# Ordering of the input square sums on the scalar engine and of the per-group value copies on GpSimd in a fused two-block transformer kernel

A Trainium2 kernel in raw Bass, reviewed for correctness before it was run.

## The reference

~~~python
import jax, jax.numpy as jnp
from jax import lax
import numpy as np
D_MODEL = 2048
BATCH = 1
SEQ = 256
DEPTH = 1
CHUNK = 64
H_A = 8
DK_A = 128
DV_A = 128
D_A = H_A * DK_A
H_B = 8
DH_B = 128
D_B = H_B * DH_B
N_PAST_CHUNKS = 8
BAND = N_PAST_CHUNKS + 1
REL_FUTURE = CHUNK - 1
REL_PAST = 2 * CHUNK - 1
N_REL = REL_FUTURE + REL_PAST + 1
D_FF = -(-8 * D_MODEL // (3 * 256)) * 256
N_IN = 4 * D_A + 3 * D_B + 2 * D_MODEL
EPS = 1e-6
def rms_norm(x, gain):
    xf = x.astype(jnp.float32)
    y = xf * lax.rsqrt(jnp.mean(xf * xf, axis=-1, keepdims=True) + EPS)
    return (y * gain.astype(jnp.float32)).astype(x.dtype)
def hgrn_lower_bounds(lb_logits):
    p = jax.nn.softmax(lb_logits.astype(jnp.float32), axis=0)
    return jnp.cumsum(p, axis=0)[:DEPTH]
def hgrn2_mixer(q, f_logit, i, g, lb, out_gain):
    B, T, _ = q.shape
    n_chunks = T // CHUNK
    f32 = jnp.float32
    lbf = lb.astype(f32)
    f = lbf + (1.0 - lbf) * jax.nn.sigmoid(f_logit.astype(f32))
    log_f = jnp.log(f)
    k = 1.0 - f
    qs = jax.nn.silu(q.astype(f32))
    def to_chunks(t, dh):
        return t.reshape(B, n_chunks, CHUNK, H_A, dh).transpose(1, 0, 3, 2, 4)
    qc, kc, lfc = to_chunks(qs, DK_A), to_chunks(k, DK_A), to_chunks(log_f, DK_A)
    vc = to_chunks(i.astype(f32), DV_A)
    causal = jnp.tril(jnp.ones((CHUNK, CHUNK), dtype=bool))[:, :, None]
    def step(S, inp):
        qj, kj, lfj, vj = inp
        b = jnp.cumsum(lfj, axis=2)
        o_inter = jnp.einsum('bhtk,bhkv->bhtv', qj * jnp.exp(b), S)
        rel = jnp.where(causal, b[:, :, :, None, :] - b[:, :, None, :, :], -jnp.inf)
        decay = jnp.exp(rel)
        scores = jnp.einsum('bhtk,bhsk,bhtsk->bhts', qj, kj, decay)
        o_intra = jnp.einsum('bhts,bhsv->bhtv', scores, vj)
        b_last = b[:, :, -1:, :]
        S_new = jnp.exp(b_last[:, :, 0, :, None]) * S + jnp.einsum(
            'bhsk,bhsv->bhkv', kj * jnp.exp(b_last - b), vj)
        return S_new, o_inter + o_intra
    S0 = jnp.zeros((B, H_A, DK_A, DV_A), f32)
    _, o = lax.scan(step, S0, (qc, kc, lfc, vc))
    o = o.transpose(1, 0, 3, 2, 4).reshape(B, T, H_A, DV_A)
    o = o * lax.rsqrt(jnp.mean(o * o, axis=-1, keepdims=True) + EPS)
    o = o.reshape(B, T, D_A) * out_gain.astype(f32)
    o = o * jax.nn.silu(g.astype(f32))
    return o.astype(q.dtype)
def head_rms_norm(t, gain):
    tf = t.astype(jnp.float32)
    y = tf * lax.rsqrt(jnp.mean(tf * tf, axis=-1, keepdims=True) + EPS)
    return y * gain.astype(jnp.float32)
def chunked_relpos_attention(q, k, v, q_gain, k_gain, rel_bias):
    B, T, _ = q.shape
    n_chunks = T // CHUNK
    def heads(t):
        return t.reshape(B, n_chunks, CHUNK, H_B, DH_B).transpose(0, 3, 1, 2, 4)
    qh = head_rms_norm(heads(q), q_gain)
    kh = head_rms_norm(heads(k), k_gain)
    vh = heads(v).astype(jnp.float32)
    pad = ((0, 0), (0, 0), (N_PAST_CHUNKS, 0), (0, 0), (0, 0))
    band_idx = jnp.arange(n_chunks)[:, None] + jnp.arange(BAND)[None, :]
    k_band = jnp.pad(kh, pad)[:, :, band_idx].reshape(B, H_B, n_chunks, BAND * CHUNK, DH_B)
    v_band = jnp.pad(vh, pad)[:, :, band_idx].reshape(B, H_B, n_chunks, BAND * CHUNK, DH_B)
    q_pos = jnp.arange(n_chunks)[:, None] * CHUNK + jnp.arange(CHUNK)[None, :]
    k_chunk = band_idx - N_PAST_CHUNKS
    k_pos = (k_chunk[:, :, None] * CHUNK + jnp.arange(CHUNK)[None, None, :]).reshape(
        n_chunks, BAND * CHUNK)
    valid = k_pos >= 0
    dist = q_pos[:, :, None] - k_pos[:, None, :]
    rel_idx = jnp.clip(dist, -REL_FUTURE, REL_PAST) + REL_FUTURE
    bias = rel_bias.astype(jnp.float32)[:, rel_idx]
    scale = DH_B ** -0.5
    scores = jnp.einsum('bhnqd,bhnkd->bhnqk', qh, k_band) * scale + bias[None]
    scores = jnp.where(valid[None, None, :, None, :], scores, -jnp.inf)
    p = jax.nn.softmax(scores, axis=-1)
    o = jnp.einsum('bhnqk,bhnkd->bhnqd', p, v_band)
    return o.transpose(0, 2, 3, 1, 4).reshape(B, T, D_B).astype(q.dtype)
def first_inputs(seed: int = 0) -> dict:
    key = jax.random.key(seed)
    ks = jax.random.split(key, 16)
    f32 = jnp.float32
    def nrm(k, shape, scale):
        return jax.random.normal(k, shape, f32) * scale
    return {
        "x": nrm(ks[0], (BATCH, SEQ, D_MODEL), 1.0),
        "w_in": nrm(ks[1], (DEPTH, D_MODEL, N_IN), D_MODEL ** -0.5),
        "b_gate": nrm(ks[2], (DEPTH, 2 * D_MODEL), 0.02),
        "norm_mix": 1.0 + nrm(ks[3], (DEPTH, D_MODEL), 0.02),
        "norm_ffn": 1.0 + nrm(ks[4], (DEPTH, D_MODEL), 0.02),
        "hgrn_lb_logits": nrm(ks[5], (DEPTH + 1, D_A), 0.5),
        "hgrn_out_gain": 1.0 + nrm(ks[6], (DEPTH, D_A), 0.02),
        "q_gain": 1.0 + nrm(ks[7], (DEPTH, DH_B), 0.02),
        "k_gain": 1.0 + nrm(ks[8], (DEPTH, DH_B), 0.02),
        "rel_bias": nrm(ks[9], (DEPTH, H_B, N_REL), 0.1),
        "w_proj_a": nrm(ks[10], (DEPTH, D_A, D_MODEL), D_A ** -0.5),
        "w_proj_b": nrm(ks[11], (DEPTH, D_B, D_MODEL), D_B ** -0.5),
        "w_out": nrm(ks[12], (DEPTH, D_MODEL, D_MODEL), D_MODEL ** -0.5),
        "w_ffn_in": nrm(ks[13], (DEPTH, D_MODEL, 2 * D_FF), D_MODEL ** -0.5),
        "w_ffn_out": nrm(ks[14], (DEPTH, D_FF, D_MODEL), D_FF ** -0.5),
    }
def first_block(x, w_in, b_gate, norm_mix, norm_ffn, hgrn_lb_logits, hgrn_out_gain,
              q_gain, k_gain, rel_bias, w_proj_a, w_proj_b, w_out, w_ffn_in, w_ffn_out):
    lower_bounds = hgrn_lower_bounds(hgrn_lb_logits)
    split_pts = [D_A, 2 * D_A, 3 * D_A, 4 * D_A,
                 4 * D_A + D_B, 4 * D_A + 2 * D_B, 4 * D_A + 3 * D_B]
    for l in range(DEPTH):
        h = rms_norm(x, norm_mix[l])
        proj = jnp.einsum('btd,dn->btn', h, w_in[l])
        q_a, f_a, i_a, g_a, q_b, k_b, v_b, gate_logits = jnp.split(proj, split_pts, axis=-1)
        gates = jax.nn.sigmoid((gate_logits + b_gate[l]).astype(jnp.float32)).astype(x.dtype)
        gate_a, gate_b = jnp.split(gates, 2, axis=-1)
        y_a = hgrn2_mixer(q_a, f_a, i_a, g_a, lower_bounds[l], hgrn_out_gain[l])
        y_b = chunked_relpos_attention(q_b, k_b, v_b, q_gain[l], k_gain[l], rel_bias[l])
        merged = (gate_a * jnp.einsum('btc,cd->btd', y_a, w_proj_a[l])
                  + gate_b * jnp.einsum('btc,cd->btd', y_b, w_proj_b[l]))
        x = x + jnp.einsum('btd,de->bte', merged, w_out[l])
        h = rms_norm(x, norm_ffn[l])
        gate_up = jnp.einsum('btd,df->btf', h, w_ffn_in[l])
        ff_gate, ff_up = jnp.split(gate_up, 2, axis=-1)
        x = x + jnp.einsum('btf,fd->btd', jax.nn.silu(ff_gate) * ff_up, w_ffn_out[l])
    return x
N_MIXERS = 3
EXPAND = 2
D_INNER = EXPAND * D_MODEL
CHUNK_2 = 128
A_GROUPS = 8
A_GROUP_DIM = D_INNER // A_GROUPS
B_GROUPS = 8
B_GROUP_DIM = D_INNER // B_GROUPS
POOL_WINDOWS = (2, 4, 8, 16)
C_GROUPS = len(POOL_WINDOWS)
C_GROUP_DIM = D_INNER // C_GROUPS
def _layers_of_kind(kind):
    return len(range(kind, DEPTH, N_MIXERS))
def rmsnorm(x, g):
    xf = x.astype(jnp.float32)
    y = xf * lax.rsqrt(jnp.mean(xf * xf, axis=-1, keepdims=True) + EPS)
    return (y * g.astype(jnp.float32)).astype(x.dtype)
def gmlp_mixer(h, w_in, v_gain, w_s, b_s):
    bsz, seq, _ = h.shape
    z = h @ w_in
    u, v, gate = jnp.split(z, 3, axis=-1)
    u = jax.nn.gelu(u)
    v = rmsnorm(jax.nn.gelu(v), v_gain)
    vc = v.reshape(bsz, seq // CHUNK_2, CHUNK_2, A_GROUPS, A_GROUP_DIM)
    sv = jnp.einsum('gpq,bnqgc->bnpgc', w_s, vc) + b_s.T[None, None, :, :, None]
    y = u * sv.reshape(bsz, seq, D_INNER)
    return y, gate
def fourier_mixer(h, w_in, w_mix):
    bsz, seq, _ = h.shape
    z = h @ w_in
    xb, gate = jnp.split(z, 2, axis=-1)
    xg = xb.reshape(bsz, seq, B_GROUPS, B_GROUP_DIM).astype(jnp.float32)
    f = jnp.fft.fft2(xg, axes=(1, 3), norm="ortho").real.astype(xb.dtype)
    y = jnp.einsum('bsgc,gcd->bsgd', f, w_mix).reshape(bsz, seq, D_INNER)
    return y, gate
def pool_mixer(h, w_in, w_mix, scale):
    bsz, seq, _ = h.shape
    z = h @ w_in
    xc, gate = jnp.split(z, 2, axis=-1)
    xg = xc.reshape(bsz, seq, C_GROUPS, C_GROUP_DIM)
    t = jnp.arange(seq)
    pooled = []
    for gi, w in enumerate(POOL_WINDOWS):
        xi = xg[:, :, gi, :].astype(jnp.float32)
        csum = jnp.pad(lax.cumsum(xi, axis=1), ((0, 0), (1, 0), (0, 0)))
        lo = jnp.clip(t - w // 2, 0, seq - 1)
        hi = jnp.clip(t + w - 1 - w // 2, 0, seq - 1)
        wsum = jnp.take(csum, hi + 1, axis=1) - jnp.take(csum, lo, axis=1)
        cnt = (hi - lo + 1).astype(jnp.float32)[None, :, None]
        pooled.append(wsum / cnt - xi)
    p = jnp.stack(pooled, axis=2).astype(xc.dtype)
    y = jnp.einsum('bsgc,gcd->bsgd', p, w_mix).reshape(bsz, seq, D_INNER) * scale
    return y, gate
def second_inputs(seed: int = 0) -> dict:
    key = jax.random.key(seed)
    ks = jax.random.split(key, 20)
    na, nb, nc = _layers_of_kind(0), _layers_of_kind(1), _layers_of_kind(2)
    f32 = jnp.float32
    nrm = lambda k, shape, s: jax.random.normal(k, shape, f32) * s
    din = D_MODEL ** -0.5
    dout = D_INNER ** -0.5
    return {
        "x": jax.random.normal(ks[0], (BATCH, SEQ, D_MODEL), f32),
        "a_norm": 1.0 + nrm(ks[1], (na, D_MODEL), 0.05),
        "a_w_in": nrm(ks[2], (na, D_MODEL, 3 * D_INNER), din),
        "a_v_gain": 1.0 + nrm(ks[3], (na, D_INNER), 0.05),
        "a_w_s": nrm(ks[4], (na, A_GROUPS, CHUNK_2, CHUNK_2), 0.5 * CHUNK_2 ** -0.5),
        "a_b_s": 1.0 + nrm(ks[5], (na, A_GROUPS, CHUNK_2), 0.1),
        "a_w_out": nrm(ks[6], (na, D_INNER, D_MODEL), dout),
        "b_norm": 1.0 + nrm(ks[7], (nb, D_MODEL), 0.05),
        "b_w_in": nrm(ks[8], (nb, D_MODEL, 2 * D_INNER), din),
        "b_w_mix": nrm(ks[9], (nb, B_GROUPS, B_GROUP_DIM, B_GROUP_DIM), B_GROUP_DIM ** -0.5),
        "b_w_out": nrm(ks[10], (nb, D_INNER, D_MODEL), dout),
        "c_norm": 1.0 + nrm(ks[11], (nc, D_MODEL), 0.05),
        "c_w_in": nrm(ks[12], (nc, D_MODEL, 2 * D_INNER), din),
        "c_w_mix": nrm(ks[13], (nc, C_GROUPS, C_GROUP_DIM, C_GROUP_DIM), C_GROUP_DIM ** -0.5),
        "c_scale": 1.0 + nrm(ks[14], (nc, D_INNER), 0.1),
        "c_w_out": nrm(ks[15], (nc, D_INNER, D_MODEL), dout),
        "final_norm": 1.0 + nrm(ks[16], (D_MODEL,), 0.05),
    }
def second_block(x, a_norm, a_w_in, a_v_gain, a_w_s, a_b_s, a_w_out,
              b_norm, b_w_in, b_w_mix, b_w_out,
              c_norm, c_w_in, c_w_mix, c_scale, c_w_out, final_norm):
    for i in range(DEPTH):
        kind, j = i % N_MIXERS, i // N_MIXERS
        if kind == 0:
            h = rmsnorm(x, a_norm[j])
            y, gate = gmlp_mixer(h, a_w_in[j], a_v_gain[j], a_w_s[j], a_b_s[j])
            w_out = a_w_out[j]
        elif kind == 1:
            h = rmsnorm(x, b_norm[j])
            y, gate = fourier_mixer(h, b_w_in[j], b_w_mix[j])
            w_out = b_w_out[j]
        else:
            h = rmsnorm(x, c_norm[j])
            y, gate = pool_mixer(h, c_w_in[j], c_w_mix[j], c_scale[j])
            w_out = c_w_out[j]
        x = x + (y * jax.nn.silu(gate)) @ w_out
    return rmsnorm(x, final_norm)
def setup_inputs(seed=0):
    out = dict(first_inputs(seed))
    for name, value in second_inputs(seed + 1).items():
        if name != "x":
            out[name + "_2"] = value
    return out
def reference(
    x, w_in, b_gate, norm_mix, norm_ffn, hgrn_lb_logits, hgrn_out_gain, q_gain, k_gain,
    rel_bias, w_proj_a, w_proj_b, w_out, w_ffn_in, w_ffn_out, a_norm_2, a_w_in_2, a_v_gain_2,
    a_w_s_2, a_b_s_2, a_w_out_2, b_norm_2, b_w_in_2, b_w_mix_2, b_w_out_2, c_norm_2, c_w_in_2,
    c_w_mix_2, c_scale_2, c_w_out_2, final_norm_2,
):
    x = first_block(
        x, w_in, b_gate, norm_mix, norm_ffn, hgrn_lb_logits, hgrn_out_gain, q_gain, k_gain,
        rel_bias, w_proj_a, w_proj_b, w_out, w_ffn_in, w_ffn_out,
    )
    return second_block(
        x, a_norm_2, a_w_in_2, a_v_gain_2, a_w_s_2, a_b_s_2, a_w_out_2, b_norm_2, b_w_in_2,
        b_w_mix_2, b_w_out_2, c_norm_2, c_w_in_2, c_w_mix_2, c_scale_2, c_w_out_2, final_norm_2,
    )
_drawn_inputs = setup_inputs
def setup_inputs(seed=0):
    import zlib
    import numpy as np
    out = dict(_drawn_inputs(seed))
    spreads = {}
    factors = {'b_gate': 8.0,
     'norm_mix': 5.113,
     'norm_ffn': 15.246,
     'hgrn_lb_logits': 2.679,
     'hgrn_out_gain': 7.382,
     'q_gain': 8.0,
     'k_gain': 8.0,
     'rel_bias': 22.373,
     'a_v_gain_2': 59.624,
     'a_norm_2': 8.0,
     'a_b_s_2': 8.0}
    for name, (base, spread) in spreads.items():
        noise = np.random.default_rng([zlib.crc32(name.encode()), seed]).standard_normal(out[name].shape)
        drawn = base * np.exp(spread * noise) if base else spread * noise
        out[name] = __import__('jax').numpy.asarray(drawn.astype(out[name].dtype))
    for name, factor in factors.items():
        out[name] = (out[name] * factor).astype(out[name].dtype)
    return out
~~~

## The kernel before

This version failed with a data race:

~~~text
RaceCondition: Single-core race (core 0)
WRITE(wide_80) without proper synchronization with prior op WRITE(wide_80) which is Activation instruction #16, but this WRITE is only synchronized with Activation instructions through #14.
Prior Instruction I-2297 : ACT Activation out=[dt.float32@wide_80_set:[[2048, 128], [1, 1024]], dt.float32@small_98_set+16:[[64, 128], [1, 1]]] in=[dt.float32@x_tok_54_set:[[4096, 128], [1, 1024]], 0, 1, 0] func=ActivationFunctionType.Square 
Current Instruction I-2314 : ACT Activation out=[dt.float32@wide_80_set:[[2048, 128], [1, 1024]], dt.float32@small_98_set+17:[[64, 128], [1, 1]]] in=[dt.float32@x_tok_54_set+1024:[[4096, 128], [1, 1024]], 0, 1, 0] func=ActivationFunctionType.Square 
~~~

Parts that the change does not touch are left out, as marked.

~~~python
from contextlib import ExitStack
import concourse.bass as bass
from concourse import mybir
ALU = mybir.AluOpType
ACT = mybir.ActivationFunctionType
F32 = mybir.dt.float32
F32R = mybir.dt.float32r
AX_X = mybir.AxisListType.X
P = 128
T = 256
TB = T // P
D = 2048
DT = D // P
H = 8
DH = 128
DM = H * DH
CHUNK = 64
N_REL = 191
REL_FUTURE = CHUNK - 1
FF = 5632
FT = FF // P
E2 = 4096
ET = E2 // P
G = 8
EPS = 1e-6
NEG = -3.0e38
LN_MIN = 2.0 ** -64
NB = 512
UK = 2
RING = 4
LEVELS = 8
MASKED = 7
EXT = 384
WARM = 8
# ... lines 35 to 55 left out
def build(nc, x, w_in, b_gate, norm_mix, norm_ffn, lb_logits, out_gain, q_gain, k_gain, rel_bias,
# ... lines 57 to 59 left out
    with ctx:
# ... lines 61 to 77 left out
        a_lo = new("a_lo", [DT, T], F32R)
        x_tok = new("x_tok", [TB, D])
        gain_fin = at("gain_fin", [1, D], a_at)
        shared = top[0]
        top[0] += 88 * 1024
        KB = 1024
# ... lines 84 to 111 left out
        wide = new("wide", [LEVELS, T])
        wide4 = wide[:].rearrange("p a t -> p (a t)")
        silu_g = wide4[:, 0:TB * NB].rearrange("p (b n) -> p b n", b=TB)
        ff_tok = wide4[:, TB * NB:2 * TB * NB].rearrange("p (b n) -> p b n", b=TB)
        ws_raw = at("ws_raw", [G, P], wide_at + 4 * KB)
        scan_at = top[0]
# ... lines 118 to 149 left out
        mpos = small[:, 42:44]
        ssx2 = small[:, 16:20].rearrange("p (b c) -> p b c", b=TB)
        r_tok = small[:, 44:46]
        pick = small[:, 46:46 + 2 * H - 1]
        r_x = at("r_x", [1, T], total_at)
        gp = ctx.enter_context(nc.psum_tensor("gp", [P, 2, 2, NB], F32))
        mx = ctx.enter_context(nc.psum_tensor("mx", [P, 4, NB], F32))
        turn_a, turn_b = mx[:, 2:4].rearrange("p a n -> p (a n)"), mx[:, 2:4].rearrange("p a (c t) -> p (a c) t", c=2)
        ext = nc.dram_tensor("ext", [H, EXT], F32, kind="Internal").ap()
        hankel = nc.dram_tensor("hankel", [H, P, T], F32, kind="Internal").ap()
        def sem(name):
            return ctx.enter_context(nc.semaphore(name))
# ... lines 162 to 182 left out
        gain_mix_in = sem("gain_mix_in")
        x_squared = sem("x_squared")
        x_summed = sem("x_summed")
        x_rooted = sem("x_rooted")
# ... lines 187 to 196 left out
        lb_max = sem("lb_max")
        sums = sem("sums")
        sums2 = sem("sums2")
        rstd_ready = sem("rstd_ready")
        evac_v = sem("evac_v")
        sig_ready = sem("sig_ready")
        silu_ready = sem("silu_ready")
        pre_ready = sem("pre_ready")
        ln_ready = sem("ln_ready")
        z_ready = sem("z_ready")
        e_ready = sem("e_ready")
        qk_ready = sem("qk_ready")
        prod_done = sem("prod_done")
        p_ready = sem("p_ready")
        cross_copied = sem("cross_copied")
        v_ready = sem("v_ready")
        head_ready = sem("head_ready")
        pv_done = sem("pv_done")
        o_copied = sem("o_copied")
        sq_ready = sem("sq_ready")
        ms_done = sem("ms_done")
        factors_ready = sem("factors_ready")
        factors_spread = sem("factors_spread")
        factors_used = sem("factors_used")
        qk_normed = sem("qk_normed")
        hank_in = sem("hank_in")
        s_done = sem("s_done")
        max_done = sem("max_done")
        exp_done = sem("exp_done")
        pn_ready = sem("pn_ready")
        pt_done = sem("pt_done")
        pt_copied = sem("pt_copied")
        ws_in = sem("ws_in")
        bs_in = sem("bs_in")
        ws_turned = sem("ws_turned")
        ws_ready = sem("ws_ready")
        sv_done = sem("sv_done")
        sv_used = sem("sv_used")
        v_one_in = sem("v_one_in")
        mixer_ready = sem("mixer_ready")
        gain_in = sem("gain_in")
        fin_squared = sem("fin_squared")
        rows_a = sem("rows_a")
        rows_v = sem("rows_v")
        out_done = sem("out_done")
        a_op, ff_op, y_op = (a_hi, a_lo), (ff_hi, ff_lo), (y_hi, y_lo)
        ya_op, m_op = (ya_hi, ya_lo), (m_hi, m_lo)
        S = [
            Segment(w_in, "T", 2, D, (0, NB), 2 * NB, a_op),
            Segment(w_in, "N", 2, D, (2 * DM, 2 * DM + NB), 4 * DM, a_op),
            Segment(w_in, "T", 3, D, (3 * DM, 3 * DM + NB), 2 * NB, a_op),
            Segment(w_in, "T", 4, D, (7 * DM, 7 * DM + NB), 2 * NB, a_op),
            Segment(w_proj_a, "T", 2, DM, (0, NB), 2 * NB, ya_op),
            Segment(w_proj_b, "T", 2, DM, (0, NB), 2 * NB, a_op),
            Segment(w_out, "N", 2, D, (0, NB), 2 * NB, m_op),
            Segment(w_ffn_in, "N", FF // NB, D, (0, FF), NB, a_op),
            Segment(w_ffn_out, "N", 2, FF, (0, NB), 2 * NB, ff_op),
            Segment(a_w_in, "N", 4, D, (E2, E2 + NB), 2 * NB, a_op),
            Segment(a_w_in, "N", G, D, (0, 2 * E2), NB, a_op),
            Segment(a_w_out, "N", 2, E2, (0, NB), 2 * NB, y_op),
        ]
        QF, IV, GQK, GATES, PROJ_A, PROJ_B, OUT, FFN_IN, FFN_OUT, V_IN, UG_IN, Y_OUT = range(len(S))
        unit0, block0 = [0], [0]
        for s in S:
            unit0.append(unit0[-1] + s.steps * s.pair)
            block0.append(block0[-1] + s.steps * 2)
        OPS = {QF: DT, PROJ_A: H, PROJ_B: H, OUT: DT, FFN_IN: DT, FFN_OUT: FT, V_IN: DT, Y_OUT: ET}
        ALONE = (QF, FFN_IN, FFN_OUT, V_IN, Y_OUT)
        op0, hi0, n, n_hi = {}, {}, 0, 0
        for k in range(len(S)):
            op0[k], hi0[k] = n, n_hi
            n += OPS.get(k, 0)
            n_hi += 0 if k in ALONE else OPS.get(k, 0)
        TURN_H2, TURN_FF, TURN_H3, TURN_Y = 0, 4, 4 + S[FFN_IN].steps, 8 + S[FFN_IN].steps
        def freed(k, i):
            return i + (block0[k] // 2 + 1)
        def after(k, i, units):
            return i * S[k].pair + (unit0[k] + units)
        block = ctx.enter_context(nc.Block())
        @block.sync
        def _(sp):
            def load_x(q):
                cols = slice(q * NB, (q + 1) * NB)
                for b in range(TB):
                    sp.dma_start(x_tok[:, b, cols], x[b * P:(b + 1) * P, cols]).then_inc(x_in[q], 16)
            load_x(0)
            def load(k, i):
                s = S[k]
                for j in range(s.pair):
                    if (k, i) == (0, 0) and j in (2, 4):
                        load_x(j // 2)
                        if j == 4:
                            load_x(3)
                    if (k, i) != (0, 0) or j >= RING:
                        sp.wait_ge(lo_ready, after(k, i, j + 1 - RING))
                    u = j % s.units
                    c = s.first[j // s.units]
                    src = s.w[u * UK * P:(u + 1) * UK * P, bass.ds(i * s.stride + c, NB)]
                    sp.dma_start(raw[:, j % RING], src.rearrange("(k p) n -> p k n", p=P)).then_inc(
                        raw_in[j % RING], 16)
            load(0, 0)
            with sp.Fori(1, S[0].steps) as i:
                load(0, i)
            for k in range(1, len(S)):
                with sp.Fori(0, S[k].steps) as i:
                    load(k, i)
            for c in range(2):
                half = slice(c * D // 2, (c + 1) * D // 2)
                for b, rows in ((1, rows_v), (0, rows_a)):
                    sp.wait_ge(rows, c + 1)
                    sp.dma_start(out[b * P:(b + 1) * P, half], x_tok[:, b, half]).then_inc(out_done, 16)
            sp.wait_ge(out_done, 16 * 2 * TB)
        @block.gpsimd
        def _(pool):
            own = Chain(pool, gp_self)
            own.link(pool.memset(ident[:], 0.0))
            own.link(pool.memset(flip[:], 0.0))
            pool.affine_select(out=ident[:], in_=ident[:], compare_op=ALU.not_equal, fill=1.0, base=0,
                               pattern=[[-1, P]], channel_multiplier=1).then_inc(consts, 1)
            pool.affine_select(out=flip[:], in_=flip[:], compare_op=ALU.not_equal, fill=1.0,
                               base=1 - P, pattern=[[1, P]], channel_multiplier=1).then_inc(consts, 1)
            rows = [(0, 16, norm_ffn, 16), (0, 32, a_norm, 16), (0, 48, b_gate, 32),
                    (0, 80, a_v_gain, 32), (1, 0, lb_logits, 16), (1, 16, out_gain, 8), (1, 24, q_gain, 1),
                    (1, 25, k_gain, 1)]
            for which, r, src, n in rows:
                pool.dma_start(vec_rows[r:r + n, which], src.rearrange("(r n) -> r n", n=P)).then_inc(vec_in, 16)
            pool.dma_start(p_t[0:H, REL_FUTURE + 1:REL_FUTURE + 1 + N_REL], rel_bias).then_inc(rel_in, 16)
            own.link(pool.memset(masks[:], 0.0))
            pool.affine_select(out=masks[:, 0], in_=masks[:, 0], compare_op=ALU.not_equal, fill=1.0,
                               base=0, pattern=[[-1, P]], channel_multiplier=1).then_inc(consts, 1)
            for l in range(MASKED - 1):
                w = 1 << l
                half = masks[:, 1 + l].rearrange("p (b h j) -> p b h j", h=2, j=w)[:, :, 1, :]
                own.link(pool.memset(half, 1.0))
                own.link(pool.affine_select(out=half, in_=half, compare_op=ALU.is_ge, fill=0.0, base=0,
                                            pattern=[[-2 * w, P // (2 * w)], [0, w]], channel_multiplier=1))
                pool.affine_select(out=half, in_=half, compare_op=ALU.is_ge, fill=0.0, base=w - 1,
                                   pattern=[[2 * w, P // (2 * w)], [0, w]],
                                   channel_multiplier=-1).then_inc(consts, 1)
            pool.wait_ge(ext_made, 1)
            pool.dma_start(ext, ext_sb).then_inc(ext_out, 16)
            pool.wait_ge(ext_out, 16)
            pool.dma_start(hankel, bass.AP(ext.tensor, 0, [[EXT, H], [1, P], [1, T]])).then_inc(hankel_out, 16)
            def weigh(h, buf):
                pool.wait_ge(e_ready, h + 1)
                pool.tensor_copy(key_head[buf][:], keys[:, bass.ds(h, 1)].rearrange("p a t -> p (a t)")).then_inc(head_ready, 1)
                for l in range(LEVELS):
                    w = 1 << l
                    two = decay[buf][:, l].rearrange("p (b h j) -> p b h j", h=2, j=w)
                    qh = q_a[:, bass.ds(h, 1)].rearrange("p a (b h j) -> p (a b) h j", h=2, j=w)
                    kh = keys[:, bass.ds(h, 1)].rearrange("p a (b h j) -> p (a b) h j", h=2, j=w)
                    pool.tensor_tensor(two[:, :, 1, :], two[:, :, 1, :], qh[:, :, 1, :], ALU.mult)
                    last = pool.tensor_tensor(two[:, :, 0, :], two[:, :, 0, :], kh[:, :, 0, :], ALU.mult)
                last.then_inc(qk_ready, 1)
            def head_values(h, which):
                pool.wait_ge(pv_done, h + (H * which + 1))
                pool.tensor_copy(v_head[:], val[:, which, :, bass.ds(h * DH, DH)]).then_inc(v_ready, 1)
            pool.wait_ge(pre_ready, 2)
            weigh(0, 0)
            pool.wait_ge(bank_free[1], 1 + block0[IV] // 2 + 1)
            head_values(0, 0)
            with pool.Fori(0, H // 2 - 1) as i:
                weigh(i * 2 + 1, 1)
                head_values(i * 2 + 1, 0)
                weigh(i * 2 + 2, 0)
                head_values(i * 2 + 2, 0)
            weigh(H - 1, 1)
            head_values(H - 1, 0)
            pool.wait_ge(sig_ready, 3)
            pool.tensor_tensor(keys[:], keys[:], g_a[:, 0], ALU.mult).then_inc(silu_ready, 1)
            pool.wait_ge(prod_done, 3 * H + 1)
            pool.wait_ge(hankel_out, 16)
            with pool.Fori(0, H) as h:
                pool.wait_ge(s_done, h + 1)
                pool.dma_start(hank[:], hankel[bass.ds(h, 1)].rearrange("a p t -> p (a t)")).then_inc(hank_in, 16)
                pool.wait_ge(qk_normed, 1)
                pool.tensor_copy(q_head[:], g_a[:, 1, bass.ds(h, 1)].rearrange("p a t -> p (a t)")).then_inc(head_ready, 1)
                head_values(h, 1)
            pool.wait_ge(op_ready, op0[V_IN] + DT)
            pool.dma_start(ws_raw[:], a_w_s.rearrange("g p q -> p g q")).then_inc(ws_in, 16)
            pool.dma_start(bs_all[:].rearrange("p g n -> p (g n)"), a_b_s.partition_broadcast(P)).then_inc(bs_in, 16)
            with pool.Fori(0, G) as g:
                pool.wait_ge(sv_done, g + 1)
                pool.tensor_copy(v_one[:], v_g[:, bass.ds(g, 1)].rearrange("p a b n -> p (a b) n")).then_inc(v_one_in, 1)
            pool.wait_ge(unit_used, unit0[Y_OUT])
            pool.dma_start(gain_fin[:, 0], final_norm.partition_broadcast(P)).then_inc(gain_in, 16)
        @block.scalar
        def _(act):
            own = Chain(act, act_self)
            def split(slot, use, used):
                act.wait_ge(raw_in[slot], use)
                if used is not None:
                    act.wait_ge(unit_used, used)
                act.activation(w_hi[:, slot], raw[:, slot], ACT.Copy).then_inc(hi_ready, 1)
            def step(k, i, evac, last=False, mid=None):
                s = S[k]
                for j in range(s.pair):
                    if not (last and j >= s.pair - RING):
                        n = unit0[k] + RING + j
                        split(j % RING, i * (16 * s.pair // RING) + 16 * (n // RING + 1),
                              after(k, i, j + 1))
                    if j % s.units == s.units - 1:
                        b = j // s.units
                        act.wait_ge(unit_used, after(k, i, j + 1))
                        evac(i, b)
                    if mid is not None:
                        mid(i, j)
            def run(k, evac, per=0, final=False, mid=None, begin=0, end=None):
                steps = (S[k].steps if end is None else end) - final
                if steps - begin == 1:
                    step(k, begin, evac, mid=mid)
                else:
                    with act.Fori(begin, steps) as i:
                        own.enter(i - begin if begin else i, per)
                        step(k, i, evac, mid=mid)
                        own.leave(steps - begin)
                if final:
                    step(k, steps, evac, last=True, mid=mid)
            def none(i, b):
                pass
            act.dma_start(vec_rows[0:DT, 0], norm_mix.rearrange("(r n) -> r n", n=P)).then_inc(gain_mix_in, 16)
            act.wait_ge(warm, 1)
            act.activation(small[:, 62:63], eps_c, ACT.Copy)
            act.wait_ge(vec_ready, 1)
            def x_hi(g):
                act.wait_ge(turned, g + 1)
                for m in (2 * g, 2 * g + 1):
                    ins = act.activation(a_hi[:, m], mx[:, g % 4, (m % 2) * T:(m % 2 + 1) * T], ACT.Copy, scale=col(GAIN_MIX + m))
                ins.then_inc(turned_out, 1)
            for g in range(0, RING, 2):
                x_hi(g)
                x_hi(g + 1)
                split(g, 16, None)
                split(g + 1, 16, None)
            act.sem_inc(o_copied, 1)
            act.sem_inc(exp_done, 1)
            def rms(dst, src, dim):
                return act.activation(dst, src, ACT.Sqrt, scale=1.0 / dim, bias=eps_c[0:dst.shape[0]])
            def x_squares(c):
                half = slice(c * D // 2, (c + 1) * D // 2)
                for b in range(TB):
                    ins = act.activation(wide4[:, b * D // 2:(b + 1) * D // 2], x_tok[:, b, half], ACT.Square,
                                         accum_out=ssx2[:, b, c:c + 1])
                ins.then_inc(x_squared, 1)
            def x_root(i, j):
                if j == 0:
                    x_squares(0)
                if j < 2:
                    x_hi(2 * j + 4)
                    x_hi(2 * j + 5)
                if j == 1:
                    x_squares(1)
                if j == 2:
                    act.wait_ge(x_summed, 1)
                    rms(rx, ssx, D).then_inc(x_rooted, 1)
                if j == 5:
                    act.wait_ge(lb_max, 1)
                    act.activation(lbw[:, 2:4], lbw[:, 2:4], ACT.Exp).then_inc(lb_exp, 1)
            run(QF, none, mid=x_root, end=1)
            run(QF, none, begin=1)
            act.wait_ge(x_inverse, 1)
            def copied(k):
                for b in range(2):
                    act.wait_ge(bank_free[b], 1 + block0[k + 1] // 2)
            def decay_exp(h, buf):
                act.wait_ge(z_ready, h + 1)
                act.activation(decay[buf][:], decay[buf][:], ACT.Exp).then_inc(e_ready, 1)
            def hgrn_first(i, j):
                if j == 0:
                    copied(QF)
                    act.activation(wide[:], q_a, ACT.Sigmoid).then_inc(sig_ready, 1)
                if j == 1:
                    act.activation(f_a, f_a, ACT.Sigmoid).then_inc(sig_ready, 1)
                if j == 4:
                    act.wait_ge(pre_ready, 1)
                    act.activation(f_a, f_a, ACT.Ln).then_inc(ln_ready, 1)
                if j == 11:
                    decay_exp(0, 0)
            def val_out(i, b):
                for t in range(TB):
                    ins = act.activation(val[:, bass.ds(i, 1), t, b * NB:(b + 1) * NB].rearrange("p a n -> p (a n)"), gp[:, b, t],
                                         ACT.Copy, scale=rx[:, t:t + 1])
                ins.then_inc(bank_free[b], 1)
            run(IV, val_out, mid=hgrn_first, end=1)
            run(IV, val_out, begin=1)
            def cross_copy(h):
                act.wait_ge(prod_done, h * 3 + 4)
                act.wait_ge(pv_done, h + 1)
                act.activation(p_t[:, P:2 * P], mx[:, 3, 0:P], ACT.Copy).then_inc(cross_copied, 1)
            def hgrn(i, j):
                h, u, b = i * 2 + j // 8, j % 8, j // 8
                if u == 2 and not (isinstance(i, int) and b == 1):
                    decay_exp(h + 1, 1 - b)
                if u == 5:
                    cross_copy(h)
                if u == 7:
                    act.wait_ge(pv_done, h + 2)
                    act.activation(q_a[:, bass.ds(h, 1)].rearrange("p a t -> p (a t)"), mx[:, 3, T:2 * T], ACT.Copy).then_inc(o_copied, 1)
            run(GQK, none, mid=hgrn)
            def gate_sigmoid(i, tile0):
                for m in range(4):
                    one = gates[:, bass.ds(tile0 + m, 1)]
                    ins = act.activation(one, one, ACT.Sigmoid, bias=vec[:, 0, bass.ds(tile0 + (B_GATE + m), 1)])
                ins.then_inc(gates_ready, 1)
            def gates_before(i, half):
                act.wait_ge(bank_free[half], i + (block0[GATES] // 2 + 1))
                gate_sigmoid(i, i * 8 + (4 * half - 8))
            def squares(r):
                if r:
                    act.wait_ge(ms_done, r)
                act.activation(wide[:], (q_a, q_b, k_b)[r], ACT.Square).then_inc(sq_ready, 1)
            def hgrn_end(i, j):
                hgrn(i + 3, j)
                if j == 15:
                    copied(GQK)
                    act.wait_ge(o_copied, H + 1)
                    squares(0)
            def norms(i, j):
                if j in (3, 7):
                    squares(j // 4 + 1)
                for r in range(3):
                    if j == 4 * r + 1:
                        act.wait_ge(ms_done, r + 1)
                        rms(part[0:H], mx[0:H, 2, 0:T], DH).then_inc(rstd_ready, 1)
                if j == 0:
                    act.activation(keys[:], g_a[:, 0], ACT.Sigmoid).then_inc(sig_ready, 1)
                if j in (0, 13):
                    gates_before(i, j // 13)
                if j == 8:
                    act.wait_ge(mixer_ready, 1)
                    act.activation(ya_hi[:], q_a, ACT.Copy).then_inc(op_hi, H)
            def attention(i, j):
                h, u = (i - 2) * 4 + j // 4, j % 4
                if u == 0:
                    act.wait_ge(max_done, h + 1)
                    act.activation(p_n[:, 0:P], mx[:, 0, 0:P], ACT.Exp, bias=mneg[:, 0:1], accum_out=psum_[:, 0:1])
                    act.activation(p_n[:, P:3 * P], mx[:, 0, P:3 * P], ACT.Exp, bias=mneg[:, 1:2],
                                   accum_out=psum_[:, 1:2]).then_inc(exp_done, 1)
                if j in (1, 9):
                    gates_before(i, j // 8)
                if u == 2:
                    act.wait_ge(pt_done, h + 1)
                    act.activation(p_t[:], mx[:, 1, 0:3 * P], ACT.Copy).then_inc(pt_copied, 1)
                if u == 3:
                    act.wait_ge(pv_done, h + (H + 2))
                    act.activation(g_a[:, 1, bass.ds(h, 1)].rearrange("p a t -> p (a t)"), mx[:, 3, T:2 * T], ACT.Copy).then_inc(o_copied, 1)
            run(GATES, none, mid=hgrn_end, end=1)
            run(GATES, none, mid=norms, begin=1, end=2)
            run(GATES, none, mid=attention, begin=2)
            act.wait_ge(unit_used, unit0[PROJ_A])
            act.wait_ge(o_copied, 2 * H + 1)
            for c in range(2):
                act.activation(a_hi[:, 4 * c:4 * c + 4], q_b[:, 4 * c:4 * c + 4], ACT.Copy).then_inc(op_hi, 4)
            def last_gates(i, j):
                if j == 2:
                    for b in range(2):
                        act.wait_ge(bank_free[b], block0[GATES] // 2 + 1 + S[GATES].steps)
                    gate_sigmoid(i, i * 4 + (2 * DT - 8))
            run(PROJ_A, none, mid=last_gates)
            def merged(i, b):
                act.wait_ge(evac_v, i * 2 + (b + 1))
                act.activation(m_hi[:, bass.ds(i * 8 + 4 * b, 4)], gates[:, bass.ds(i * 8 + 4 * b, 4)], ACT.Copy).then_inc(op_hi, 4)
            run(PROJ_B, merged)
            def squared(k, i, b):
                act.wait_ge(bank_free[b], freed(k, i + 1))
                n = 2 * i + b
                for t in range(TB):
                    ins = act.activation(wide4[:, t * NB:(t + 1) * NB], x_tok[:, t, n * NB:(n + 1) * NB], ACT.Square,
                                         accum_out=ssf[:, t, n:n + 1])
                if n == 3:
                    ins.then_inc(sq_ready, 1)
            def stat_hi(n, turn, gain):
                act.wait_ge(tile_turned, turn + n + 1)
                for m in range(4):
                    ins = act.activation(a_hi[:, 4 * n + m], turn_b[:, m], ACT.Copy, scale=col(gain + 4 * n + m))
                ins.then_inc(tile_hi, 1)
            def residual(k, turn, gain):
                def evac(i, b):
                    if (i, b) != (1, 1):
                        squared(k, i, b)
                def mid(i, j):
                    units = S[k].units
                    if j % units == 1 and (i, j) != (0, 1):
                        stat_hi(2 * i + j // units - 1, turn, gain)
                return evac, mid
            def norm_root(i, j):
                if j == 4:
                    act.wait_ge(sums2, 1)
                    rms(r_tok, tot, D).then_inc(rstd_ready, 1)
            out_evac, out_hi = residual(OUT, TURN_H2, GAIN_FFN)
            run(OUT, out_evac, mid=out_hi, end=1)
            run(OUT, out_evac, mid=out_hi, begin=1)
            def ffn(i, b):
                if b == 0:
                    act.wait_ge(bank_free[1], freed(FFN_IN, i))
                    for t in range(TB):
                        ins = act.activation(silu_g[:, t], gp[:, 0, t], ACT.Silu, scale=r_tok[:, t:t + 1])
                    ins.then_inc(bank_free[0], 1)
            def ff_split(i):
                act.wait_ge(tile_turned, i + (TURN_FF + 1))
                act.activation(ff_hi[:, bass.ds(i * 4, 4)].rearrange("p a t -> p (a t)"), turn_a, ACT.Copy).then_inc(tile_hi, 1)
            def ffn_first(i, j):
                if j == 0:
                    squared(OUT, 1, 1)
                if j == 1:
                    stat_hi(3, TURN_H2, GAIN_FFN)
                norm_root(i, j)
                if j == 6:
                    act.wait_ge(scale_ready, 1)
            def ffn_mid(i, j):
                if j == 1:
                    ff_split(i - 1)
            run(FFN_IN, ffn, mid=ffn_first, end=1)
            run(FFN_IN, ffn, mid=ffn_mid, begin=1)
            fo_evac, fo_hi = residual(FFN_OUT, TURN_H3, GAIN_A)
            def fo_first(i, j):
                if j == 1:
                    ff_split(S[FFN_IN].steps - 1)
                fo_hi(i, j)
            run(FFN_OUT, fo_evac, mid=fo_first, end=1)
            run(FFN_OUT, fo_evac, mid=fo_hi, begin=1)
            def v_first(i, j):
                if j == 0:
                    squared(FFN_OUT, 1, 1)
# ... lines 621 to 627 left out
            def v_out(i, b):
# ... lines 629 to 631 left out
                for t in range(TB):
                    dst = v_g[:, bass.ds(i * 2 + b, 1), t].rearrange("p a n -> p (a n)")
                    ins = act.activation(wide4[:, t * NB:(t + 1) * NB], dst, ACT.Square,
                                         accum_out=ssv[:, t, bass.ds(i * 2 + b, 1)])
                own.link(ins)
                act.sem_inc(bank_free[b], 1)
            run(V_IN, v_out, mid=v_first, end=1)
            run(V_IN, v_out, per=6, begin=1)
            act.sem_inc(sums, 1)
            act.wait_ge(sums2, 3)
            rms(rv, tot, E2).then_inc(rstd_ready, 1)
# ... lines 643 to 665 left out
            def fin(i, b):
                for t in range(TB):
                    act.wait_ge(evac_v, 5 + 2 * (2 * i + b) + t)
                    ins = act.activation(wide4[:, t * NB:(t + 1) * NB], x_tok[:, t, (2 * i + b) * NB:(2 * i + b + 1) * NB],
                                         ACT.Square, accum_out=ssf[:, t, 2 * i + b:2 * i + b + 1])
                own.link(ins)
                act.sem_inc(fin_squared, 1)
            run(Y_OUT, fin, final=True, mid=y_last)
            act.wait_ge(sums2, 4)
            rms(rf, tot, D).then_inc(rstd_ready, 1)
            act.wait_ge(scale_ready, 3)
            for c in range(2):
                half = x_tok[:, 0, c * D // 2:(c + 1) * D // 2]
                act.activation(half, half, ACT.Copy, scale=rf[:, 0:1]).then_inc(rows_a, 1)
        @block.vector
        def _(dve):
# ... lines 682 to 724 left out
            for g in range(0, RING, 2):
# ... lines 726 to 728 left out
                split(g + 1, g + 2)
            dve.sem_inc(p_ready, 1)
            dve.sem_inc(sv_used, 1)
            dve.sem_inc(w_ready, 1)
            def scaled(dst, b, factors):
                dve.tensor_tensor(dst, gp[:, b].rearrange("p a (c t) -> p (a c) t", c=2), factors[:].broadcast_to([P, 4, T]),
                                  ALU.mult).then_inc(bank_free[b], 1)
            def channel_vectors():
# ... lines 737 to 743 left out
                own.link(dve.tensor_scalar(gq_c, vec[:, 1, Q_GAIN:Q_GAIN + 1], DH ** -0.5, None, ALU.mult))
                dve.sem_inc(vec_ready, 1)
                own.link(dve.tensor_copy(ident_r[:], ident[:, 0:H]))
                l0, l1 = vec[:, 1, LB0:LB0 + H], vec[:, 1, LB1:LB1 + H]
# ... lines 748 to 756 left out
            def x_inverse_(i, j):
# ... lines 758 to 760 left out
                if j == 1:
                    dve.wait_ge(x_squared, 2)
                    dve.tensor_reduce(ssx, ssx2, AX_X, ALU.add).then_inc(x_summed, 1)
                if j == 4:
                    channel_vectors()
# ... lines 766 to 908 left out
            def proj_b(i, b):
                ga = gates[:, bass.ds(i * 8 + 4 * b, 4)].rearrange("p (a c) t -> p a (c t)", a=2)
                gb = gates[:, bass.ds(i * 8 + (DT + 4 * b), 4)].rearrange("p (a c) t -> p a (c t)", a=2)
                own.link(dve.tensor_tensor(gb, gp[:, b], gb, ALU.mult))
                dve.sem_inc(bank_free[b], 1)
                own.link(dve.tensor_tensor(ga, ga, gb, ALU.add))
                dve.sem_inc(evac_v, 1)
                dve.wait_ge(op_hi, i * 8 + (hi0[OUT] + 4 * b + 4))
                four = bass.ds(i * 8 + 4 * b, 4)
# ... lines 918 to 929 left out
            def residual(k, turn, gain):
                def evac(i, b):
                    n = 2 * i + b
                    for t in range(TB):
                        xn = x_tok[:, t, n * NB:(n + 1) * NB]
                        ins = dve.tensor_tensor(xn, gp[:, b, t], xn, ALU.add)
                    ins.then_inc(bank_free[b], 1)
# ... lines 937 to 941 left out
            def mean_square(r):
                dve.wait_ge(sq_ready, 4 + r)
                own.link(dve.tensor_reduce(tot, ssf, AX_X, ALU.add))
                dve.sem_inc(sums2, 1)
            def token_scale(r):
                dve.wait_ge(rstd_ready, 4 + r)
# ... lines 948 to 991 left out
            run(V_IN, none, begin=1)
            dve.wait_ge(sums, 1)
            own.link(dve.tensor_reduce(tot, ssv, AX_X, ALU.add))
            dve.sem_inc(sums2, 1)
            dve.wait_ge(rstd_ready, 6)
            own.link(dve.reciprocal(rv, rv))
# ... lines 998 to 1032 left out
            def fin(i, b):
                for t in range(TB):
                    xf = x_tok[:, t, (2 * i + b) * NB:(2 * i + b + 1) * NB]
                    own.link(dve.tensor_tensor(xf, gp[:, b, t], xf, ALU.add))
                    dve.sem_inc(evac_v, 1)
                dve.sem_inc(bank_free[b], 1)
            def times_gain(n):
                dve.wait_ge(fin_squared, n + 1)
                cols = slice(n * NB, (n + 1) * NB)
                return dve.tensor_tensor(x_tok[:, :, cols], x_tok[:, :, cols], gain_fin[:, :, cols].broadcast_to([P, TB, NB]), ALU.mult)
            def fin_gain(i, j):
                if (i, j) == (0, 2):
# ... lines 1045 to 1054 left out
            own.link(dve.tensor_reduce(tot, ssf, AX_X, ALU.add))
            dve.sem_inc(sums2, 1)
            own.link(times_gain(3))
            dve.wait_ge(rstd_ready, 7)
            own.link(dve.reciprocal(rf, rf))
            dve.sem_inc(scale_ready, 1)
            for c in range(2):
                half = x_tok[:, 1, c * D // 2:(c + 1) * D // 2]
                dve.tensor_scalar(half, half, rf[:, 1:2], None, ALU.mult).then_inc(rows_v, 1)
        @block.tensor
        def _(pe):
# ... lines 1066 to 1111 left out
            def turn_in(q):
                pe.wait_ge(x_in[q], 16 * TB)
                for g in (2 * q, 2 * q + 1):
                    if g >= 4:
                        pe.wait_ge(op_ready, 2 * (g - 3))
                    for b in range(TB):
                        for m in (2 * g, 2 * g + 1):
                            ins = pe.transpose(mx[:, g % 4, (m % 2) * T + b * P:(m % 2) * T + (b + 1) * P],
                                               x_tok[:, b, m * P:(m + 1) * P], ident[:])
                    ins.then_inc(turned, 1)
            def turn_vectors():
# ... lines 1123 to 1127 left out
            for credit in (prod_done, pv_done, s_done, sv_done):
                pe.sem_inc(credit, 1)
            def x_spread_(i, j):
                if j == 0:
# ... lines 1132 to 1235 left out
            def turn_x(k, i, b, done):
                pe.wait_ge(bank_free[b], freed(k, i + 1))
                n = 2 * i + b
                turn(lambda t, m: x_tok[:, t, n * NB + m * P:n * NB + (m + 1) * P], done + 4 * n)
            def turn_ff(i):
                pe.wait_ge(bank_free[1], freed(FFN_IN, i + 1))
# ... lines 1242 to 1303 left out
def kernel(**inputs):
# ... lines 1305 to 1309 left out
    def given(name):
        a = np.ascontiguousarray(inputs[name])
        arrays[name + "_in"] = a
        return nc.dram_tensor(name + "_in", a.shape, F32, kind="ExternalInput").ap()
    one = lambda name: given(name)[0]
    out = nc.dram_tensor("result", [1, T, D], F32, kind="ExternalOutput").ap()
# ... lines 1316 to 1323 left out
~~~

## The change

The scalar engine forms the per-token sum of squares of `x` in two column halves. It uses `wide` as scratch for the squares and `accum_out` for the sums, and each activation is now chained through the engine's own semaphore before `x_squared` is raised. In the spatial-gating stage, GpSimd copies one group of `v_g` at a time into `v_one` for the tensor engine. It now starts that loop once the scalar engine has raised `sums`, which marks the whole of V_IN as evacuated.

~~~diff
--- before.py
+++ after.py
@@ -374,8 +374,9 @@
                 head_values(h, 1)
             pool.wait_ge(op_ready, op0[V_IN] + DT)
             pool.dma_start(ws_raw[:], a_w_s.rearrange("g p q -> p g q")).then_inc(ws_in, 16)
             pool.dma_start(bs_all[:].rearrange("p g n -> p (g n)"), a_b_s.partition_broadcast(P)).then_inc(bs_in, 16)
+            pool.wait_ge(sums, 1)
             with pool.Fori(0, G) as g:
                 pool.wait_ge(sv_done, g + 1)
                 pool.tensor_copy(v_one[:], v_g[:, bass.ds(g, 1)].rearrange("p a b n -> p (a b) n")).then_inc(v_one_in, 1)
             pool.wait_ge(unit_used, unit0[Y_OUT])
@@ -434,11 +435,11 @@
                 return act.activation(dst, src, ACT.Sqrt, scale=1.0 / dim, bias=eps_c[0:dst.shape[0]])
             def x_squares(c):
                 half = slice(c * D // 2, (c + 1) * D // 2)
                 for b in range(TB):
-                    ins = act.activation(wide4[:, b * D // 2:(b + 1) * D // 2], x_tok[:, b, half], ACT.Square,
-                                         accum_out=ssx2[:, b, c:c + 1])
-                ins.then_inc(x_squared, 1)
+                    own.link(act.activation(wide4[:, b * D // 2:(b + 1) * D // 2], x_tok[:, b, half], ACT.Square,
+                                            accum_out=ssx2[:, b, c:c + 1]))
+                act.sem_inc(x_squared, 1)
             def x_root(i, j):
                 if j == 0:
                     x_squares(0)
                 if j < 2:
~~~

## The check

The check is the build for the chip, then a run in the instruction-level simulator with its race detector on. The run must end, and the outputs must be finite and agree with the reference within bounds. The ways it can end:

A. it passes
B. a data race: two accesses to the same memory (SBUF, PSUM or DRAM) that nothing orders, a PSUM bank conflict among them
C. a semaphore race: a wait that different increments can meet, or an increment or clear that is not ordered with a wait and can change what the wait sees
D. deadlock or hang: instructions wait on each other for ever, whether the build finds the cycle, the simulator stops, or the run times out
E. NaN or inf turns up in an output or on the way
F. wrong values: finite, but they differ from the reference by more than the check allows
G. a read of memory that was never written or still holds another tile's data, or an access out of bounds
H. the build refuses the kernel: no space, an operand or instruction that the hardware rules do not allow, or a check of the builder such as low-precision accumulation
I. the chip stops the program with an error

## The review, before the run

**Scratch `wide` in `x_squares`.** The reported pair was the b=0 activation of half 0 against the b=0 activation of half 1, both writing `wide4[:, 0:1024]`. Each activation is now inside `own.link(...)`. Elsewhere the kernel follows a link directly with a bare `sem_inc` (`own.link(ins)` then `act.sem_inc(fin_squared, 1)`), so a link includes the wait for completion. All four writes are therefore ordered on the scalar engine. The next visible writer, `act.activation(wide[:], q_a, ACT.Sigmoid)` in IV, follows those waits.

**Sums `ssx2`.** The scalar engine writes columns 16 to 19, one per (b, c). `act.sem_inc(x_squared, 1)` runs after the link and is reached twice, at j=0 and j=1. DVE waits `x_squared` at 2 before `tensor_reduce(ssx, ssx2, ...)`. The counts match.

**Input `x_tok`.** The scalar engine never waits on `x_in`. `x_squares(0)` follows `x_hi(0..3)`, whose `turned` increments come after PE waited for `x_in[0]` and `x_in[1]`. `x_squares(1)` follows `x_hi(4..7)`, which covers quarters 2 and 3. DVE's later residual writes come after its `x_squared` wait.

**Chain counts.** `run(QF, none, mid=x_root, end=1)` has one step, so it is unrolled and adds four static links. The chain thus enters V_IN at 4 instead of 0. V_IN's first step already moved that base before the loop entered with `per=6`, so a nonzero base is supported. Loops with `per=0` contain no visible link. A link waits only for its own engine and can close no cycle.

**Cycle through `x_squared`.** DVE blocks at j=1. The scalar engine's path to `x_squares(1)` needs `turned` up to 8, and PE's g=7 needs `op_ready` at 8, the low parts of groups 0 to 3. The reported failure was already inside `x_squares(1)`, so that path was reached.

**`v_g` to `v_one`.** PE raises `sv_done` by one at the start, so `pool.wait_ge(sv_done, g + 1)` does not hold g=0. The preceding `op_ready` wait only shows that V_IN's operand exists. `pool.wait_ge(sums, 1)` closes this: `act.sem_inc(sums, 1)` follows the whole V_IN run, and every `v_out` ends in a link. Later trips reuse `v_one` only after `sv_done` reaches g+1.

**Deadlock from the new wait.** Both DMAs, `ws_in` and `bs_in`, are issued before it. V_IN should need nothing from `v_one_in`, because the spatial product needs `rv`, which follows `sums`. The visible code raises `sums` once, and DVE waits for the same value 1.

**Same hazard elsewhere.** `squared` reuses `wide4[:, 0:1024]` without a link. Between two evacuations there are eight units. The second waits `unit_used` for unit 15, whose weights were split at j=11, after the first squares at j=7. Completion therefore returns through `hi_ready`, PE and `unit_used`. `squared(OUT, 1, 1)` at j=0 against the `silu_g` write at j=7 closes likewise through unit 7, split at j=3. `v_out` and `fin` link their last activation.

**Later counts.** `rstd_ready` is 3 after the head norms, then 4, 5, 6 and 7, as waited. `sums2` is waited at 1 to 4. `sq_ready` is waited at 4 and 5.

**PSUM, space, numerics.** The change touches no PSUM bank, allocates no tile and leaves the arithmetic alone.

**Least trust.** DVE's code after `reciprocal(rv, rv)` is not shown. If it rescaled `v_g` in place, `sums` would be too early a gate for GpSimd. The visible names (`ws_turned`, `ws_ready`) point to folding `rv` into the spatial weights instead. The second doubt is that the stages after the first QF step have not been shown to run in this form. Other initial credits might admit an early first trip, although `head_values(0, 0)` and the `hank` load carry explicit phase waits.

Chances: A 0.63, B 0.19, C 0.03, D 0.04, E 0.02, F 0.05, G 0.02, H 0.01, I 0.01.

Forecast: A

## The result

The version passed the check. It also gave the right result on a Trainium2 chip.

## Why

**The scratch that raced.** The earlier run names the pair. Its prior instruction writes `wide` columns 0 to 1023 with its sum at `small` +16, and the current one writes the same columns with its sum at +17. Since `ssx2` is `small[:, 16:20]` viewed as (b, c), these are b=0 of half 0 and b=0 of half 1, that is `x_squares(0)` and `x_squares(1)`.

Both calls run on the scalar engine one unit apart, at j=0 and j=1. What lies between them reports older work. `turned` comes from PE. The split at j=1 waits `unit_used` for units 0 and 1, whose weights were split before the step began. The new `own.link(act.activation(wide4[...]` makes every square complete before the engine goes on. The tool's complaint about this pair is gone in the version that passed.

**The sums.** `act.sem_inc(x_squared, 1)` is now a bare increment, no longer attached to the activation. It is safe only because the links come first. DVE waits `dve.wait_ge(x_squared, 2)`, and the two calls raise it exactly twice. Keeping the bare `sem_inc` but dropping the link would let DVE's `tensor_reduce(ssx, ssx2, ...)` start with nothing in the printed code ordering it after the last sums (not run).

**The chain's base.** The step with `x_root` is run with `end=1`, so it is unrolled and adds four links outside any loop. The later loop `run(V_IN, v_out, per=6, begin=1)` is given a count per trip, read here as its number of links because the body of `Chain` is left out. On that reading, two evacuations a trip with `per=6` mean three links each; one is printed, `own.link(ins)`. Putting the new links inside a loop run with `per=0` would have made that count wrong (not run).

**`v_g` into `v_one`.** PE raises `sv_done` once at its start, so `pool.wait_ge(sv_done, g + 1)` does not hold the first trip. The older wait, `op_ready` at `op0[V_IN] + DT`, concerns V_IN's operand rather than its output. The added `pool.wait_ge(sums, 1)` does concern the output. In scalar-engine order, both V_IN runs come first, each `v_out` ends in a link, and only then does `act.sem_inc(sums, 1)` run. The unguarded first trip reads group 0, which V_IN's first evacuation writes, so a signal raised before that evacuation would not have ordered the copy after the write (not run).

**No new cycle.** On the scalar engine `sums` is raised before `act.wait_ge(sums2, 3)`. On GpSimd the wait stands after both `ws_in` and `bs_in` DMAs and before the loop that raises `v_one_in`. The printed scalar code up to `sums` waits on no semaphore that GpSimd raises later. Placing the wait ahead of the two DMAs would have held them until V_IN had ended; the lines that wait for `ws_in` and `bs_in` are left out, so whether that could close a cycle cannot be read here (not run).

**Similar code left alone.** `squared` writes `wide4` without a link, yet passed. In OUT its two evacuations in a step are eight units apart, and in FFN_OUT, with 22 units to a column block, they are further apart. In OUT the second waits for unit 15, split at j=11, after the first squares at j=7. A split runs only four units ahead, so the signal through PE returns in time.

**Not settled.** No run has only one of the two edits. The earlier run stopped at the first race, so it does not show whether the `sums` wait was needed for the check. No run shows whether a link on the last activation of each call would have been enough. The body of `Chain` is left out; that `link` waits for completion follows from how it is used and from the race having gone.

## On a chip

The version did give the right result on a Trainium2 chip, but one result covers the timings of that execution only. The Trainium skill's page "PSUM — Partial Sum Buffer" says colliding readers can get wrong data near the edge of the overlap window even without the error being raised, and that `has_written` bits persist from earlier kernels. How the result varies with timing or with the kernel run before it is not shown here.

## The review in hindsight

The forecast was right. Two steps decided it. The first read the reported pair as b=0 of both halves and matched the new code with the kernel's own pattern of a link followed by a bare `sem_inc`. The second saw that the initial credit on `sv_done` leaves the first trip open, and that `sums` follows every linked `v_out`.

The search for the same hazard elsewhere was also sound: counting eight units between evacuations against a split four units ahead explains why `squared` needs no link in OUT, and FFN_OUT's evacuations are further apart. Applying that count to `x_squares` would have said why the old code raced: its two calls are one unit apart, closer than the four-unit lead. The review closed that place by the link alone.

Its doubt about DVE rescaling `v_g` after `reciprocal(rv, rv)` concerned lines that are left out. The check found no fault there.

## What to carry to other kernels

When the scalar engine reuses a scratch buffer, find a wait or an explicit drain that proves the earlier write complete; program order alone did not satisfy the race detector here. Where completion comes back through a ring of buffers, compare the distance between the two uses with the ring's depth. When an increment is moved from an instruction to a bare `sem_inc`, a completion wait or an explicit drain must stand before it; the Trainium skill's page "PSUM — Partial Sum Buffer" says a sequencer increment is not a completion signal. A wait that a semaphore's starting credit already meets does not guard the first trip, so name the wait that does.
